# A change to a kernel

A Trainium2 kernel in raw Bass. Each change is traced through the code before it is run; then its result is given, and at the end why.

## The inputs

From the reference program:

~~~python
D_MODEL = 2048
BATCH = 1
SEQ = 256
DEPTH = 1
GMLP_WIDTH = 1024
GMLP_GROUPS = 8
GMLP_GROUP_DIM = GMLP_WIDTH // GMLP_GROUPS
CHUNK = 128
ATTN_HEADS = 8
HEAD_DIM = 128
ATTN_WIDTH = ATTN_HEADS * HEAD_DIM
Q_LORA_RANK = 512
IDX_HEADS = 16
IDX_HEAD_DIM = 64
IDX_ROPE_DIM = 32
INDEX_TOPK = 256
QUERY_BLOCK = 128
ROPE_THETA = 10000.0
FFN_HIDDEN = -(-8 * D_MODEL // (3 * 256)) * 256
N_MOD = 6
NORM_EPS = 1e-6
COL_UV = 0
COL_QLAT = COL_UV + 2 * GMLP_WIDTH
COL_K = COL_QLAT + Q_LORA_RANK
COL_V = COL_K + ATTN_WIDTH
COL_KIDX = COL_V + ATTN_WIDTH
COL_IDXW = COL_KIDX + IDX_HEAD_DIM
COL_GATE = COL_IDXW + IDX_HEADS
IN_COLS = COL_GATE + 2 * D_MODEL
DEPTH_2 = 2
N_A_LAYERS = DEPTH_2 // 2
N_B_LAYERS = DEPTH_2 - N_A_LAYERS
RMS_EPS = 1e-6
E_A = D_MODEL
POOL_WINDOWS = (2, 4, 8, 16)
N_POOL_GROUPS = len(POOL_WINDOWS)
POOL_GROUP_DIM = E_A // N_POOL_GROUPS
HEADS_PER_GROUP = D_MODEL // HEAD_DIM
DILATED_PAIRS = ((128, 1), (512, 4), (2048, 16))
NEG_INF = -1e30
def setup_inputs(seed=0):
    out = dict(first_inputs(seed))
    for name, value in second_inputs(seed + 1).items():
        if name != "x":
            out[name + "_2"] = value
    return out
def setup_inputs(seed=0):
    import zlib
    import numpy as np
    out = dict(_drawn_inputs(seed))
    spreads = {}
    factors = {'gmlp_ln_b': 8.0, 'kidx_ln_b': 5.438, 'norm_kv_2': 3.58, 'norm_b_2': 3.432}
    for name, (base, spread) in spreads.items():
        noise = np.random.default_rng([zlib.crc32(name.encode()), seed]).standard_normal(out[name].shape)
        drawn = base * np.exp(spread * noise) if base else spread * noise
        out[name] = __import__('jax').numpy.asarray(drawn.astype(out[name].dtype))
    for name, factor in factors.items():
        out[name] = (out[name] * factor).astype(out[name].dtype)
    return out
~~~

## The kernel

This version passes the check below. Parts that the changes do not touch are left out, as marked.

~~~python
from contextlib import ExitStack, contextmanager
import numpy as np
import concourse.bass as bass
from concourse import mybir
F32 = mybir.dt.float32
F32R = mybir.dt.float32r
BF16 = mybir.dt.bfloat16
ALU = mybir.AluOpType
ACT = mybir.ActivationFunctionType
AX_X = mybir.AxisListType.X
P = 128
TT = 2
T = TT * P
D = 2048
KD = D // P
N = 512
UNIT = 1024
RING = 4
# ... lines 19 to 23 left out
FFN = 5632
FT = FFN // N
# ... lines 26 to 28 left out
EPS = 1e-6
# ... lines 30 to 33 left out
START_BLOCKS = 8
LATE_BLOCKS = 16
# ... lines 36 to 41 left out
GATE_M, SCALE_F, SHIFT_F, GATE_F = (4 * (START_BLOCKS + 4 * i) for i in range(4))
A_UNITS = 4 * 19 + 8 + 8 * 8 + 4 * 8 + 4 * 8 + FT * 16 + 4 * (FK // 2) + 4 * 20 + 3 * 32
# ... lines 44 to 52 left out
MERGE0, OUT0, FFN0 = GATES0 + 64, GATES0 + 96, GATES0 + 128
# ... lines 54 to 57 left out
assert HEAD_AT[-1] + 5 < TURN0
FFN_MOD = 5
def spaced(first, units, n):
    return [first + i * units // n for i in range(n)]
LATE = spaced(GATES0 + 20, 44, 44) + spaced(MERGE0, 32, 30) + spaced(OUT0, 24, 22) + spaced(FFN0 + 8, 64, 32)
LATE_WIDE = LATE_BLOCKS // 2
assert len(LATE) == len(set(LATE)) == LATE_WIDE * KD and LATE == sorted(LATE)
START_AT = {q * PHASE + kt: (q + 1, kt) for q in range(QUARTERS - 1) for kt in range(KD)}
START_SLOTS, LATE_SLOTS = 6, 4
RING_LATE = (LATE_WIDE - 2) * KD
assert LATE[RING_LATE - 1] < FFN0 <= LATE[RING_LATE]
MODS = {unit: 1 for unit in LATE[RING_LATE:]}
LATE_SUMS = [LATE[b * KD + KD - 1] + 3 * half for b in range(LATE_WIDE) for half in range(2)]
TAKES = [unit + 5 for unit in LATE_SUMS]
RING_MODS = START_UNITS + RING_LATE
STREAM = RING_MODS + 2 * KD + A_UNITS
NARROW = [q * PHASE + PHASE - 1 for q in range(QUARTERS - 1)] + [KIDX3]
TILES_BEFORE_GATES = (QUARTERS - 1) * PARTS + 12
TILES_BEFORE_MERGE = TILES_BEFORE_GATES + 8
TILES_BEFORE_OUT_A = TILES_BEFORE_MERGE + 8 + 4 + 2 * FT + 4 + 8
TILES_BEFORE_OUT_B = TILES_BEFORE_OUT_A + 4 + 8 + HEADS2 + 4
KX_COPIED = KD // 2 + 1
KEYS_COPIED = KX_COPIED + 2, KX_COPIED + 2 + 1 + 2
COPIES_BEFORE_K2 = KEYS_COPIED[1] + 8 + HEADS1
class Counts:
    def __init__(self):
        self.n, self.turn, self.steps = {}, None, {}
    def at(self, name, div=1):
        n = self.n.get(name, 0) // div
        step = self.steps.get(name, 0)
        if self.turn is None or not step:
            return n
        assert step % div == 0
        return self.turn * (step // div) + n
    def up(self, name, k=1, div=1):
        self.n[name] = self.n.get(name, 0) + k
        return self.at(name, div)
    def slot(self, name, ring):
        assert self.turn is None or self.steps.get(name, 0) % ring == 0, name
        return self.n.get(name, 0) % ring
    @contextmanager
    def loop(self, engine, turns, **steps):
        first = dict(self.n)
# ... lines 101 to 105 left out
        done = {k: v - first.get(k, 0) for k, v in self.n.items() if v != first.get(k, 0)}
        assert done == steps, (done, steps)
        for k, s in steps.items():
            self.n[k] = first.get(k, 0) + turns * s
def two_blocks(nc, x_in, fm_in, row_in, table_in, mask1_in, mask2_in, pool_in, ws_in, kidx_in,
               wa, wb, wc, out):
    with ExitStack() as ctx:
        def sem(name):
            return ctx.enter_context(nc.semaphore(name))
        top = [nc.sbuf_base + 127 & ~127]
        def sb(name, shape, dt=F32, at=None):
            size = int(np.prod(shape[1:])) * (2 if dt == BF16 else 4)
            if at is None:
                at = top[0] + 31 & ~31
                top[0] = at + size
            return nc.alloc_sbuf_tensor_at(name, shape, dt, offset=at)
        raw = sb("raw", [P, RING, UNIT])
        hi = sb("hi", [P, RING, UNIT], F32R)
        lo = sb("lo", [P, RING, UNIT], F32R)
        x_at = top[0]
        x = sb("x", [P, TT, D])
        tok_at = top[0]
        tok = sb("tok", [P, 2, TT, N])
        junk_x = sb("junk_x", [P, TT, D], BF16, at=tok_at)
        junk = sb("junk", [P, TT, N], BF16)
        ident = sb("ident", [P, P])
        fm = sb("fm", [P, FM_COLS])
        modfm = sb("modfm", [P, 96])
        fA = sb("fA", [P, KD])
        fG = sb("fG", [P, KD])
        ropeC = sb("ropeC", [P, TT, HD])
        ropeS = sb("ropeS", [P, TT, HD])
        iropeC = sb("iropeC", [P, TT, IROPE])
        iropeS = sb("iropeS", [P, TT, IROPE])
        ones = sb("ones", [P, 1])
        ssq = sb("ssq", [P, TT])
        ssqp = sb("ssqp", [P, TT, 4])
# ... lines 143 to 148 stand in the diff
        esum = sb("esum", [P, TT])
        resum = sb("resum", [P, TT])
        best8 = sb("best8", [P, TT, 8])
        sgt = sb("sgt", [P, TT, N])
        h_at = top[0]
        Hh = sb("Hh", [P, KD, T], F32R)
        Hl = sb("Hl", [P, KD, T], F32R)
        free = top[0]
        KB = 1024
# ... lines 158 to 163 left out
        mergedh = sb("mergedh", [P, KD, T], F32R, at=free)
        mergedl = sb("mergedl", [P, KD, T], F32R, at=free + 16 * KB)
        sg_at = free + 32 * KB
        sg = sb("sg", [P, TT, 2 * D], at=sg_at)
        xn = sb("xn", [P, TT, D], at=sg_at)
# ... lines 169 to 175 left out
        mix = sb("mix", [P, TT, D], at=sg_at)
# ... lines 177 to 179 left out
        gm1 = sb("gm1", [P, D], at=sg_at + 16 * KB)
# ... lines 181 to 228 left out
        acc = ctx.enter_context(nc.psum_tensor("acc", [P, 4, N], F32))
# ... lines 230 to 237 left out
        raw_loaded = [sem(f"raw_loaded{i}") for i in range(RING)]
# ... lines 239 to 243 left out
        unit_split = sem("unit_split")
        hi_ready = sem("hi_ready")
        unit_used = sem("unit_used")
        acc_free = [sem(f"acc_free{i}") for i in range(4)]
# ... lines 248 to 259 left out
        ssq_ready = sem("ssq_ready")
# ... lines 261 to 269 left out
        idx_ready = sem("idx_ready")
        relu_ready = sem("relu_ready")
        relu_read = sem("relu_read")
        s_ready = sem("s_ready")
        att_ready = sem("att_ready")
        exp_ready = sem("exp_ready")
        p_ready = sem("p_ready")
        o_ready = sem("o_ready")
        gmlp_ready = sem("gmlp_ready")
# ... lines 279 to 286 stand in the diff
        def cols(start, n):
            return bass.ds(start, n) if not isinstance(start, int) else slice(start, start + n)
        def vec(name, k, n=1):
            return fm[:, cols(k + FM[name], n)]
        def late_sums(block):
            if block >= LATE_WIDE - 2:
                return (macc_end, macc_tok)[block % 2][:]
            return macc[:, block % 2, :]
        def part_at(part, tt):
# ... lines 296 to 302 left out
        def _(sp):
            sp.dma_start(fm[:], fm_in).then_inc(fm_loaded, 16)
            c = Counts()
            def load(src):
                s = c.slot("unit", RING)
                if c.n.get("unit", 0) >= RING:
                    sp.wait_ge(unit_split, c.at("unit") - (RING - 1))
                sp.dma_start(raw[:, s, 0:src.shape[-1]], src).then_inc(raw_loaded[s], 16)
# ... lines 311 to 315 left out
            def load_late(i):
                if i == 0:
                    sp.wait_ge(unit_used, RING + Q3B + 2)
# ... lines 319 to 348 left out
        def _(pool):
            pool.memset(ones[:], 1.0).then_inc(memory_set, 1)
# ... lines 351 to 355 left out
        def _(act):
            c = Counts()
            def split(units, n_wide=UNIT):
                for _ in range(units):
                    n = 4 * 80 if c.n.get("unit", 0) in NARROW else n_wide
                    c.up("raw", MODS.get(c.n.get("unit", 0), 0))
                    r, s = c.slot("raw", RING), c.slot("unit", RING)
                    act.wait_ge(raw_loaded[r], c.at("raw", RING) * 16 + 16)
                    c.up("raw")
                    act.wait_ge(unit_used, c.at("unit") + 1)
                    act.activation(hi[:, s, 0:n], raw[:, r, 0:n], ACT.Copy).then_inc(hi_ready, 1)
                    c.up("unit")
            def split_to(unit, n=UNIT):
                split(unit - c.n.get("unit", 0), n)
            def tile_done(ahead=RING):
                act.wait_ge(unit_used, c.at("unit") + (RING - ahead))
            def root():
                act.wait_ge(var_ready, c.up("var"))
                act.activation(std[:], var[:], ACT.Sqrt).then_inc(std_ready, 1)
            def take_hi(dst, k, b, gain=None, last=True):
                if gain is None:
                    ins = act.activation(dst[:, cols(k, 2), :], tb[:, b, :].rearrange("p (k t) -> p k t", k=2), ACT.Copy)
                else:
                    for j in range(2):
                        ins = act.activation(dst[:, cols(k + j, 1), :], tb[:, b:b + 1, j * T:(j + 1) * T], ACT.Copy,
                                             scale=gain(j))
# ... lines 382 to 387 left out
            def copy_tile(dst, k):
                for b in range(2):
                    act.wait_ge(tr_copy, c.up("copy"))
                    act.activation(dst[:, cols(k + 2 * b, 2), :], tb[:, b, :].rearrange("p (k t) -> p k t", k=2),
                                   ACT.Copy).then_inc(tb_free[b], 1)
            def read_out(dst_of, pair, func=ACT.Copy, scaled=False):
                for tt in range(TT):
                    ins = act.activation(dst_of(tt), acc[:, 2 * pair + tt, :], func,
                                         scale=rstd[:, tt:tt + 1] if scaled else 1.0)
                    ins.then_inc(acc_free[2 * pair + tt], 1)
            def square_tile(pair, col):
                tile_done(3)
                for tt in range(TT):
                    act.activation(junk[:, tt, :], acc[:, 2 * pair + tt, :], ACT.Square,
                                   accum_out=ssqp[:, tt, cols(col, 1)]).then_inc(evac, 1)
            def spread_rows(dst, banks=(2, 2, 2, 2)):
                for q, b in enumerate(banks):
                    act.wait_ge(row_ready, c.up("row"))
                    act.activation(dst[:, q * N:(q + 1) * N], tb[:, b, :], ACT.Copy).then_inc(tb_free[b], 1)
            def square_x():
                for i in range(2):
                    n = slice(i * D // 2, (i + 1) * D // 2)
                    for tt in range(TT):
                        act.wait_ge(x_ready, c.up("x"))
                        ins = act.activation(junk_x[:, tt, n], x[:, tt, n], ACT.Square, accum_out=ssqp[:, tt, i:i + 1])
                ins.then_inc(ssq_ready, 1)
            def finished(unit):
                act.wait_ge(unit_used, RING + unit + 1)
            def put_by(part):
                finished(2 + 2 * part + 1)
                for tt in range(TT):
                    b = 2 * (part % 2) + tt
                    act.activation(part_at(part, tt), acc[:, b, :], ACT.Copy).then_inc(acc_free[b], 1)
            def scale_in(q):
                act.wait_ge(fa_ready, q + 1)
                for k in range(4 * q, 4 * q + 4):
                    shift = 8 * q + 4 + k % 4
                    ins = act.activation(Hh[:, k, :] if q == 0 else xnT[:, k, :], xnT[:, k, :], ACT.Identity,
                                         scale=fA[:, k:k + 1], bias=modfm[:, shift:shift + 1])
# ... lines 427 to 436 left out
            ins.then_inc(ssq_ready, 1)
            root()
            act.wait_ge(rstd_ready, 1)
            for tt in range(TT):
                act.activation(xn[:, tt, :], x[:, tt, :], ACT.Copy, scale=rstd[:, tt:tt + 1]).then_inc(xn_ready, 1)
# ... lines 442 to 472 left out
            ins.then_inc(ssq_ready, 1)
# ... lines 474 to 476 left out
            act.activation(kxT[0:80, :], tb[0:80, 2, 0:T], ACT.Copy).then_inc(tb_free[2], 1)
            split_to(K3B)
            act.wait_ge(tr_copy, c.up("copy"))
            act.activation(kx[:], tb[:, 2, 0:TT * 80].rearrange("p (t n) -> p t n", t=TT), ACT.Copy).then_inc(tb_free[2], 1)
# ... lines 481 to 489 left out
            act.activation(kT2[64:128, 1, :], tb[64:128, 2, 0:T], ACT.Copy).then_inc(tb_free[2], 1)
# ... lines 491 to 501 left out
            for i in range(IH):
# ... lines 503 to 520 left out
                if i == 12:
                    root()
            for upto in range(GATES0 + 10, MERGE0 + 6):
# ... lines 524 to 527 left out
                if since_exp == 0 and 0 <= exp_of < HEADS1:
                    for tt, at in ((0, slice(T, T + P)), (1, slice(0, T))):
                        act.wait_ge(att_ready, c.up("att"))
                        ins = act.activation(att1[:, at], att1[:, at], ACT.Exp, bias=nmax[:, tt:tt + 1],
                                             accum_out=esum[:, tt:tt + 1])
                    ins.then_inc(exp_ready, 1)
                if since_turn == 0 and 0 <= turn_of < HEADS1:
                    act.wait_ge(tr_copy, c.up("copy"))
                    act.activation(pt1[:], tb[:, 1, 0:384], ACT.Copy).then_inc(tb_free[1], 1)
                if 0 <= upto - TURN0 - 4 < 6:
                    act.wait_ge(tr_split, c.up("split"))
                    take_hi(Hh, 2 * (upto - TURN0 - 4), (upto - TURN0) % 2)
                if upto >= MERGE0 + 4:
                    act.wait_ge(tr_split, c.up("split"))
                    take_hi(Hh, 12 + 2 * (upto - MERGE0 - 4), upto % 2)
                if since == 0 and n >= 0:
                    finished(GATES0 + 8 * n + 7)
                    read_out(lambda tt: sg[:, tt, n * N:(n + 1) * N], n % 2, ACT.Sigmoid)
            for j in range(4):
                split_to(MERGE0 + 8 * j + 14)
                take_hi_tile(mergedh, j * 4)
            for q in range(4):
# ... lines 550 to 580 stand in the diff
            spread_rows(gm2, (2, 3, 2, 3))
            for t in range(4):
                split(FK // 2 - 1)
                square_tile(t % 2, t)
                if t < 3:
                    split(1)
            root()
            split(1)
            act.wait_ge(x_ready, c.at("x") + 2 * TT)
            for k in range(KD // 2):
                act.wait_ge(tr_split, c.up("split"))
                take_hi(Hh, 2 * k, k % 4, lambda j: vec("norm_a", 2 * k + j))
            act.dma_start(poolM[:], pool_in).then_inc(pool_loaded, 16)
            act.dma_start(mask2[:], mask2_in).then_inc(mask_loaded, 16)
            square_x()
            root()
            act.wait_ge(rstd_ready, c.at("var"))
            with c.loop(act, 4, unit=20, raw=20, split=4) as g:
                split(8)
                tile_done()
                read_out(lambda tt: u[:, tt, :], 0, scaled=True)
# ... lines 602 to 607 left out
                read_out(lambda tt: sgt[:, tt, :], 1, ACT.Silu, scaled=True)
                split(4)
                take_hi_tile(zh, g * 4, lambda j: vec("scale_a", g * 4 + j))
            c.n["acc0"] = c.n["acc1"] = TILES_BEFORE_OUT_A // 2
            with c.loop(act, 2, unit=16, raw=16, split=4, acc0=1, acc1=1) as i:
                for e in range(2):
                    split(8)
                    n = c.up(f"acc{e}")
                    for tt in range(TT):
                        act.wait_ge(acc_free[2 * e + tt], n + 1)
# ... lines 618 to 627 left out
            act.wait_ge(rstd_ready, c.at("var"))
# ... lines 629 to 636 left out
            def attention(now=W, ahead=W):
# ... lines 638 to 643 left out
                for tt, at in ((1, slice(0, NG * T)), (0, slice(NG * T, NG * (T + P)))):
                    act.wait_ge(att_ready, c.up("att"))
                    ins = act.activation(att2[:, at], att2[:, at], ACT.Exp, bias=nmax[:, tt:tt + 1],
                                         accum_out=esum[:, tt:tt + 1])
# ... lines 648 to 650 left out
                act.activation(pt2[:], tb[:, 3, 0:384], ACT.Copy).then_inc(tb_free[3], 1)
# ... lines 652 to 666 left out
            for i in range(4):
                split(8 if i < 3 else 4)
                n = c.up(f"acc{i % 2}")
                for tt in range(TT):
                    act.wait_ge(acc_free[2 * (i % 2) + tt], n + 1)
# ... lines 672 to 675 left out
        def _(dve):
            c = Counts()
            def chain(ins):
                ins.then_inc(dve_chain, 1)
                dve.wait_ge(dve_chain, c.up("chain"))
            def split(units, n_wide=UNIT):
                for _ in range(units):
                    n = 4 * 80 if c.n.get("unit", 0) in NARROW else n_wide
                    if c.n.get("unit", 0) in TAKES:
                        add_up_block()
                    if c.n.get("unit", 0) in START_AT:
                        start_unit(*START_AT[c.n.get("unit", 0)])
                    if c.n.get("unit", 0) in LATE:
                        late_unit(LATE.index(c.n["unit"]))
                    r, s = c.slot("raw", RING), c.slot("unit", RING)
                    dve.wait_ge(hi_ready, c.up("unit"))
                    dve.tensor_tensor(lo[:, s, 0:n], raw[:, r, 0:n], hi[:, s, 0:n].bitcast(F32), ALU.subtract)\
                        .then_inc(unit_split, 1)
                    c.up("raw")
            def split_to(unit, n=UNIT):
                split(unit - c.n.get("unit", 0), n)
            def tile_done(ahead=RING):
                dve.wait_ge(unit_used, c.at("unit") + (RING - ahead))
            def late_unit(i):
# ... lines 700 to 705 left out
                else:
                    if block < LATE_WIDE - 2:
                        dve.wait_ge(mod_used, START_UNITS + i)
                    else:
                        dve.wait_ge(unit_split, c.n["late"])
# ... lines 711 to 714 left out
                else:
                    s = c.slot("raw", RING)
                    dve.wait_ge(raw_loaded[s], c.at("raw", RING) * 16 + 16)
# ... lines 718 to 724 left out
                else:
                    ins.then_inc(unit_split, 1)
                    c.n["late"] = c.up("raw")
            def add_up_block():
                dve.wait_ge(mod_read, c.at("took") + (QUARTERS + 2 + 1))
                dve.tensor_reduce(modfm[:, cols(c.at("took") * 4 + START_BLOCKS * 4, 4)],
                                  tb[:, 3, :].rearrange("p (q s) -> p q s", q=4), AX_X, ALU.add).then_inc(mod_taken, 1)
                c.up("took")
            def add_bias(start, n):
                dve.wait_ge(mod_taken, c.at("took") + QUARTERS)
                chain(dve.tensor_tensor(modfm[:, start:start + n], modfm[:, start:start + n], vec("b_mod", start, n), ALU.add))
            def gated_gain(gate, gain):
                dve.tensor_tensor(fG[:], modfm[:, gate:gate + KD], vec(gain, 0, KD), ALU.mult).then_inc(gate_ready, 1)
            def inverse_root():
                dve.wait_ge(std_ready, c.up("std"))
                dve.reciprocal(rstd[:], std[:]).then_inc(rstd_ready, 1)
                dve.wait_ge(rstd_ready, c.n["std"])
            def rms(n):
                dve.tensor_scalar(var[:], ssq[:], 1.0 / n, EPS, ALU.mult, ALU.add).then_inc(var_ready, 1)
                inverse_root()
            def sum_squares(parts=4):
                chain(dve.tensor_reduce(ssq[:], ssqp[:, :, 0:parts], AX_X, ALU.add))
# ... lines 747 to 757 left out
            def rotate(pair, dst, heads, dim, half, cos, sin, width=N, src=None):
# ... lines 759 to 761 left out
                for tt in range(TT):
# ... lines 763 to 770 left out
                    if src is None:
                        ins.then_inc(acc_free[2 * pair + tt], 1)
# ... lines 773 to 788 left out
            def take_lo_tile(dst, src_hi, k, gain=None, banks=(0, 1)):
                for i, b in enumerate(banks):
                    dve.wait_ge(tr_hi, c.up("hi"))
# ... lines 792 to 818 left out
            def start_input(q):
                dve.wait_ge(mod_read, 2 + q + 1)
                m, k = q * 8, q * 4
                dve.tensor_tensor(modfm[:, m:m + 8], tb[:, 3, m:m + 8], vec("b_mod", m, 8), ALU.add).then_inc(mod_taken, 1)
                dve.wait_ge(mod_taken, q + 1)
                dve.scalar_tensor_tensor(fA[:, k:k + 4], modfm[:, m:m + 4], 1.0, vec("g_pre_mix", k, 4),
                                         ALU.add, ALU.mult).then_inc(fa_ready, 1)
# ... lines 826 to 837 left out
            for kt in range(KD):
                start_unit(0, kt)
                if kt == 4:
                    dve.wait_ge(ssq_ready, c.up("ssq"))
# ... lines 842 to 846 left out
            def add_part(q, part, pair, last):
                dve.wait_ge(unit_used, RING + last + 1)
                for tt in range(TT):
                    dve.wait_ge(acc_free[2 * (part % 2) + tt], part // 2 + 2)
                    dve.tensor_tensor(part_at(part, tt), acc[:, 2 * pair + tt, :], part_at(part, tt), ALU.add)                        .then_inc(acc_free[2 * pair + tt], 1)
# ... lines 852 to 867 left out
            dve.wait_ge(ssq_ready, c.up("ssq"))
# ... lines 869 to 874 left out
            for tt in range(TT):
                dve.wait_ge(acc_free[tt], (QUARTERS - 1) * PARTS // 2 + 2)
# ... lines 877 to 902 left out
            for tt in range(TT):
                dve.wait_ge(acc_free[tt], (QUARTERS - 1) * PARTS // 2 + 3)
# ... lines 905 to 916 left out
            def add_uv(part):
                last = UV3 + 4 * (part - 4) + 1
                add_part(QUARTERS - 1, part, 1, last)
                dve.wait_ge(acc_free[3], TILES_BEFORE_GATES // 2 - 4 + part - 3 + 1)
                dve.sem_inc(uv_summed, 1)
# ... lines 922 to 926 left out
            for i in range(IH):
# ... lines 928 to 942 left out
                dve.scalar_tensor_tensor(score[:, keys[tt]], rl[:, tt, w:2 * w], weight(1), score[:, keys[tt]],
                                         ALU.mult, ALU.add).then_inc(relu_read, 1)
# ... lines 945 to 1009 left out
            for k in range(6):
                split_to(TURN0 + k + 5)
                dve.wait_ge(tr_hi, c.up("hi"))
                take_lo(Hl, Hh, 2 * k, k % 2)
            def merge_a(j):
                split_to(MERGE0 + 8 * j + 7)
                tile_done(3)
                for tt in range(TT):
                    dve.tensor_tensor(tok[:, j % 2, tt, :], acc[:, tt, :], sg[:, tt, cols(j * N, N)], ALU.mult)\
                        .then_inc(acc_free[tt], 1)
            def merge_b(j):
                split_to(MERGE0 + 8 * j + 11)
                tile_done(3)
                for tt in range(TT):
                    dve.tensor_tensor(sgt[:, tt, :], acc[:, 2 + tt, :], sg[:, tt, cols(j * N + D, N)], ALU.mult)\
                        .then_inc(acc_free[2 + tt], 1)
                for tt in range(TT):
                    dve.wait_ge(acc_free[2 + tt], j + (TILES_BEFORE_MERGE // 2 + 2))
                    ins = dve.tensor_tensor(tok[:, j % 2, tt, :], tok[:, j % 2, tt, :], sgt[:, tt, :], ALU.add)
                ins.then_inc(tok_ready, 1)
                split_to(MERGE0 + 8 * j + 14)
                take_lo_tile(mergedl, mergedh, j * 4)
            for k in range(2):
                split_to(MERGE0 + k + 5)
                dve.wait_ge(tr_hi, c.up("hi"))
                take_lo(Hl, Hh, 12 + 2 * k, k)
            add_bias(GATE_M, KD)
# ... lines 1037 to 1040 left out
            def gated_tile(dst, gains, pair, col):
                for tt in range(TT):
                    dve.wait_ge(evac, c.up("evac"))
                    dve.tensor_tensor(dst[:, tt, cols(col, N)], acc[:, 2 * pair + tt, :], gains[:, cols(col, N)], ALU.mult)\
                        .then_inc(acc_free[2 * pair + tt], 1)
            def add_normed(src):
                sum_squares()
                rms(D)
                for n in (slice(0, D // 2), slice(D // 2, D)):
# ... lines 1050 to 1070 stand in the diff
                    kt = 2 * k + j
                    ins = dve.tensor_scalar(sgt[:, k % 2, j * T:(j + 1) * T], tb[:, k % 4, j * T:(j + 1) * T], fA[:, kt:kt + 1],
                                            modfm[:, SHIFT_F + kt:SHIFT_F + kt + 1], ALU.mult, ALU.add)
# ... lines 1074 to 1086 stand in the diff
            with c.loop(dve, FT - FFN_MOD, unit=16, raw=16, hi=2) as n:
                hidden(n + FFN_MOD)
            split(FK // 2 - 1)
            for t in range(4):
                gated_tile(fmix, gm2, t % 2, t * N)
                if t < 3:
                    split(FK // 2)
            add_normed(fmix)
            split(1)
            for k in range(KD // 2):
                dve.wait_ge(tr_hi, c.up("hi"))
                take_lo(Hl, Hh, 2 * k, k % 4, lambda j: vec("norm_a", 2 * k + j))
            dve.wait_ge(ssq_ready, c.up("ssq"))
            sum_squares(2)
            rms(D)
            with c.loop(dve, 4, unit=20, raw=20, hi=4) as g:
# ... lines 1103 to 1110 left out
                take_lo_tile(zl, zh, g * 4, lambda j: vec("scale_a", g * 4 + j))
            with c.loop(dve, 2, unit=16, raw=16, hi=4) as i:
                for e in range(2):
# ... lines 1114 to 1116 left out
                    for tt in range(TT):
                        dve.tensor_tensor(tok[:, e, tt, :], acc[:, 2 * e + tt, :], x[:, tt, cols(t * N, N)], ALU.add)\
                            .then_inc(acc_free[2 * e + tt], 1)
                    for b in range(2):
                        k = t * 4 + 2 * b
                        dve.wait_ge(tr_hi, c.up("hi"))
# ... lines 1123 to 1181 left out
            for i in range(4):
# ... lines 1183 to 1186 left out
                for tt in range(TT):
                    dve.wait_ge(acc_free[2 * (i % 2) + tt], (TILES_BEFORE_OUT_B - 4 + i) // 2 + 2)
# ... lines 1189 to 1191 left out
            for i in range(4):
                split(8 if i < 3 else 4)
                tile_done(RING if i < 3 else 0)
                for tt in range(TT):
                    xt = x[:, tt, i * N:(i + 1) * N]
                    dve.tensor_tensor(xt, acc[:, 2 * (i % 2) + tt, :], xt, ALU.add).then_inc(acc_free[2 * (i % 2) + tt], 1)
# ... lines 1198 to 1201 left out
            for tt in range(TT):
                for q in range(4):
                    xt = x[:, tt, q * N:(q + 1) * N]
                    dve.scalar_tensor_tensor(xt, xt, rstd[:, tt:tt + 1], tb[:, q, :], ALU.mult, ALU.mult).then_inc(out_ready, 1)
        @block.tensor
        def _(pe):
            c = Counts()
            pe.sem_inc(unit_used, RING)
            pe.sem_inc(mod_read, 2)
            for b in range(4):
                pe.sem_inc(acc_free[b], 1)
                pe.sem_inc(tb_free[b], 1)
            def products(dst, h, l, k, s, kts, n, first, last):
                for i in range(kts):
                    for tt in range(TT):
                        a, b = h[:, k + i, tt * P:(tt + 1) * P], l[:, k + i, tt * P:(tt + 1) * P]
                        w = slice(i * n, (i + 1) * n)
                        pe.matmul(dst(tt), a, hi[:, s, w], start=first and i == 0, stop=False)
                        pe.matmul(dst(tt), a, lo[:, s, w], start=False, stop=False)
                        mm = pe.matmul(dst(tt), b, hi[:, s, w], start=False, stop=last and i == kts - 1)
                mm.then_inc(unit_used, 1)
            def open_tile(pair, n=N):
                for tt in range(TT):
                    pe.wait_ge(acc_free[2 * pair + tt], c.at(f"acc{pair}") + 1)
                c.up(f"acc{pair}")
                return lambda tt: acc[:, 2 * pair + tt, 0:n]
            def unit(dst, h, l, k, kts, n, first, last):
                s, u = c.slot("unit", RING), c.n.get("unit", 0)
                c.up("raw", 1 + MODS.get(u, 0))
                c.up("unit")
                pe.wait_ge(unit_split, c.at("raw"))
                products(dst, h, l, k, s, kts, n, first, last)
                if u in LATE_SUMS:
                    late_sum(LATE_SUMS.index(u))
            def tile(h, l, pair, units, n=N, kts=2, k=0, dst=None, before={}, after={}):
                if dst is None:
                    dst = open_tile(pair, n)
                for i in range(units):
                    if i in before:
                        before[i]()
# ... lines 1242 to 1247 stand in the diff
            def taken(*banks):
                for b in banks:
                    pe.wait_ge(tb_free[b], c.at(f"tb{b}") + 1)
            def fill(b):
                taken(b)
                c.up(f"tb{b}")
            def transpose_pair(src, b, done):
                fill(b)
# ... lines 1256 to 1262 left out
            def transpose_tok(slot, done):
                transpose_tile(lambda tt: tok[:, slot, tt, :], done)
            def turned(slot, done=tr_copy):
                pe.wait_ge(tok_ready, c.up("tok"))
                transpose_tok(slot, done)
            def late_sum(block):
                if block == 0:
                    pe.wait_ge(relu_ready, IH)
                if block // 2 < LATE_WIDE - 2:
# ... lines 1272 to 1296 left out
            pe.wait_ge(xn_ready, TT)
# ... lines 1298 to 1302 left out
            def index_unit(q):
# ... lines 1304 to 1306 left out
                pe.wait_ge(unit_split, c.at("raw"))
                for i in range(4):
# ... lines 1309 to 1312 left out
                    mm = pe.matmul(tb[0:80, 2, 0:T], hi[:, s, w], Hl[:, k, :], start=False, stop=last)
                mm.then_inc(unit_used, 1)
# ... lines 1315 to 1422 left out
            def turn_y(k):
# ... lines 1424 to 1430 left out
                split_y.append((tb_free[k % 2], c.at(f"tb{k % 2}") + 1))
            for n in range(HEADS1):
                tile(Hh, Hl, n % 2, 8, after={i: (lambda u=GATES0 + 8 * n + i: after_gate(u)) for i in range(8)})
# ... lines 1434 to 1439 left out
                ins.then_inc(row_ready, 1)
            def when_split(units):
                return {j: (lambda j=j: pe.wait_ge(*units[j])) for j in range(len(units))}
            split_now = lambda: taken(0, 1)
            tile(Hh, Hl, 0, 4, before=when_split(split_y[0:4]), after={0: lambda: turn_y(6), 1: lambda: turn_y(7)})
            tile(Hh, Hl, 1, 4, k=8, before=when_split(split_y[4:8]))
            for j in range(1, 4):
                tile(Hh, Hl, 0, 4, after={2: lambda: turned((j - 1) % 2, tr_split)})
# ... lines 1448 to 1469 stand in the diff
            with c.loop(pe, FT - FFN_MOD, unit=16, raw=16, acc0=1, acc1=1, tb0=1, tb1=1):
                next_hidden()
            def last_hidden():
                read_out(1)
                transpose_tok(0, tr_split)
                pe.wait_ge(gate_ready, 2)
                spread(lambda j: fG[:, j:j + 1], lambda q: 2 + q % 2)
            for t in range(4):
                if t == 0:
                    tile(hidh, hidl, 0, FK // 2, before={FK // 2 - 2: split_now}, after={1: last_hidden})
                else:
                    tile(hidh, hidl, t % 2, FK // 2)
            pe.wait_ge(mod_taken, c.at("late") + QUARTERS)
# ... lines 1483 to 1489 stand in the diff
                def pooled():
                    pe.wait_ge(pool_loaded, 16)
                    read_out(0)
                    for b in range(2):
                        fill(2 + b)
                        for j in range(2):
                            us = lambda s: u[:, s, (2 * b + j) * P:(2 * b + j + 1) * P]
                            m = lambda at, n: poolM[:, cols(g, 1), at:at + n].rearrange("p a t -> p (a t)")
# ... lines 1498 to 1504 left out
                tile(Hh, Hl, 0, 8, before=before, after=after)
                tile(Hh, Hl, 1, 8, after={1: pooled})
                tile(ph, pl, None, 4, kts=1, dst=lambda tt: tb[:, 2 + tt, :], before={0: group_banks})
# ... lines 1508 to 1510 left out
            pooling_group(0, before=when_split(split_by))
            with c.loop(pe, 3, unit=20, raw=20, acc0=1, acc1=1, tb0=1, tb1=1, tb2=2, tb3=2) as g:
                pooling_group(g + 1, after={1: last_group})
            with c.loop(pe, 2, unit=16, raw=16, acc0=1, acc1=1, tb0=2, tb1=2):
                for e in range(2):
                    def last_tile():
                        taken(2, 3)
                        read_out(1 - e)
                        transpose_tok(1 - e, tr_split)
                    tile(zh, zl, e, 8, before={6: split_now}, after={1: last_tile})
            def last_out():
                read_out(1)
# ... lines 1523 to 1599 left out
def _layout(a):
# ... lines 1601 to 1644 left out
    stream, at, first = [wmod[0:RING_MODS], wa[0:min(MODS)]], RING_MODS, min(MODS)
    for unit in sorted(MODS):
        stream += [wa[first:unit], wmod[at:at + 1]]
        at, first = at + 1, unit
# ... lines 1649 to 1657 left out
def kernel(**inputs):
# ... lines 1659 to 1662 left out
    for name, v in zip(_INS, _layout({k: np.asarray(v) for k, v in inputs.items()})):
        arrays[f"in_{name}_dram"] = v
        args.append(nc.dram_tensor(f"in_{name}_dram", v.shape, mybir.dt.from_np(v.dtype), kind="ExternalInput").ap())
# ... lines 1666 to 1669 left out
~~~

## The check

Each version is built for the chip and then run in the instruction-level simulator with its race detector on. The run must end, and the outputs must be finite and agree with the reference within bounds. A version can fail by a data race, a semaphore race, a deadlock, NaN or inf, wrong values, a read of memory that it has not written, or a refusal by the build. The simulator fills memory that was never written with NaN and refuses most reads of bytes that still belong to an earlier tile.

## Change 1, to the kernel above

~~~diff
--- before.py
+++ after.py
@@ -143,6 +143,7 @@
         var = sb("var", [P, TT])
         std = sb("std", [P, TT])
         rstd = sb("rstd", [P, TT])
+        rstd2 = sb("rstd2", [P, TT])
         stats = sb("stats", [P, TT, 2, 6])
         mv = sb("mv", [P, TT, 2])
         nmax = sb("nmax", [P, TT])
@@ -279,8 +280,15 @@
         v_normed = sem("v_normed")
         y_ready = sem("y_ready")
         x_ready = sem("x_ready")
+        x2_ready = sem("x2_ready")
+        xs_ready = sem("xs_ready")
         xn_ready = sem("xn_ready")
         fa_ready = sem("fa_ready")
+        half_done = sem("half_done")
+        half_squared = sem("half_squared")
+        half_std = sem("half_std")
+        half_rstd = sem("half_rstd")
+        base_ready = sem("base_ready")
         out_ready = sem("out_ready")
         dve_chain = sem("dve_chain")
         stored = sem("stored")
@@ -550,31 +558,72 @@
                 split_to(OUT0 + 7 + q)
                 act.wait_ge(row_ready, c.up("row"))
                 act.activation(gm1[:, q * N:(q + 1) * N], tb[:, 2, :], ACT.Copy).then_inc(tb_free[2], 1)
-            for t in range(4):
+            for t in range(3):
                 split_to(OUT0 + 8 * t + 11)
                 square_tile(t % 2, t)
+                if t == 0:
+                    act.activation(best8[:, 0, 0:1], ones[:], ACT.Sqrt)
                 if t == 1:
                     split_to(OUT0 + 25)
                     act.wait_ge(mod_used, START_UNITS + RING_LATE)
                     act.dma_start(x[:], x_in).then_inc(x_loaded, 16)
-            root()
-            split(1)
-            square_x()
-            root()
-            for k in range(KD // 2):
+            split_to(FFN0)
+            def half_root(tt):
+                act.wait_ge(half_squared, c.at("squared"))
+                act.wait_ge(base_ready, c.up("base"))
+                act.activation(std[:, tt:tt + 1], ssqp[:, tt, 3:4], ACT.Sqrt, scale=1.0 / D, bias=var[:, tt:tt + 1])\
+                    .then_inc(half_std, 1)
+            def chunk(i):
+                return slice(i * N, (i + 1) * N)
+            c.n["base"] = -1
+            for tt in range(TT):
+                if tt == 0:
+                    act.wait_ge(half_done, c.up("half"))
+                else:
+                    finished(FFN0 - 1)
+                act.activation(junk[:, tt, :], acc[:, 2 + tt, :], ACT.Square, accum_out=ssqp[:, tt, 3:4]).then_inc(half_squared, 1)
+                c.up("squared")
+                c.n["base"] += 1 - tt
+                half_root(tt)
+                split(1)
+                for i in range(4):
+                    act.wait_ge(x2_ready, c.up("x2"))
+                    act.activation(junk_x[:, tt, chunk(i)], x[:, tt, chunk(i)], ACT.Square, accum_out=ssqp[:, tt, i:i + 1])\
+                        .then_inc(half_squared, 1)
+                    c.up("squared")
+                half_root(tt)
+                if tt == 0:
+                    split(1)
+            def take_scaled(k):
                 act.wait_ge(tr_split, c.up("split"))
                 for j in range(2):
                     ins = act.activation(Hh[:, 2 * k + j, :], tb[:, k % 4, j * T:(j + 1) * T], ACT.Identity,
                                          scale=fA[:, 2 * k + j:2 * k + j + 1],
                                          bias=modfm[:, SHIFT_F + 2 * k + j:SHIFT_F + 2 * k + j + 1])
                 ins.then_inc(tr_hi, 1)
-            def hidden(n):
-                split(8)
+            def scale_x(i):
+                for tt in range(TT):
+                    ins = act.activation(mix[:, tt, chunk(i)], x[:, tt, chunk(i)], ACT.Copy, scale=rstd2[:, tt:tt + 1])
+                ins.then_inc(xs_ready, 1)
+            for k in range(3):
+                take_scaled(k)
+            act.wait_ge(half_rstd, 2 * TT)
+            scale_x(2)
+            split(1)
+            take_scaled(3)
+            split(1)
+            scale_x(3)
+            for k in range(4, KD // 2):
+                take_scaled(k)
+                split(1)
+            def hidden(n, first=8):
+                split(first)
                 tile_done()
                 read_out(lambda tt: sgt[:, tt, :], 0, ACT.Silu)
                 split(8)
                 take_hi_tile(hidh, n * 4)
-            for n in range(FFN_MOD):
+            hidden(0, FFN0 + 12 - c.n["unit"])
+            for n in range(1, FFN_MOD):
                 hidden(n)
             with c.loop(act, FT - FFN_MOD, unit=16, raw=16, split=2) as n:
                 hidden(n + FFN_MOD)
@@ -1050,21 +1099,42 @@
                     for tt in range(TT):
                         dve.scalar_tensor_tensor(x[:, tt, n], src[:, tt, n], rstd[:, tt:tt + 1], x[:, tt, n], ALU.mult, ALU.add)\
                             .then_inc(x_ready, 1)
-            for t in range(4):
+            for t in range(3):
                 split_to(OUT0 + 8 * t + 11)
-                if t == 3:
-                    add_bias(SCALE_F, 2 * KD)
-                    dve.scalar_tensor_tensor(fA[:], modfm[:, SCALE_F:SCALE_F + KD], 1.0, vec("g_pre_ffn", 0, KD), ALU.add, ALU.mult)
                 gated_tile(mix, gm1, t % 2, t * N)
+            split_to(FFN0)
+            add_bias(SCALE_F, 2 * KD)
+            dve.scalar_tensor_tensor(fA[:], modfm[:, SCALE_F:SCALE_F + KD], 1.0, vec("g_pre_ffn", 0, KD), ALU.add, ALU.mult)
+            chain(dve.tensor_reduce(ssq[:], ssqp[:, :, 0:3], AX_X, ALU.add))
+            dve.tensor_scalar(var[:], ssq[:], 1.0 / D, EPS, ALU.mult, ALU.add).then_inc(base_ready, 1)
             dve.wait_ge(x_loaded, 2 * 16)
-            add_normed(mix)
-            split(1)
-            dve.wait_ge(ssq_ready, c.up("ssq"))
-            sum_squares(2)
-            rms(D)
-            for n in (slice(0, D // 2), slice(D // 2, D)):
-                for tt in range(TT):
-                    dve.tensor_scalar(mix[:, tt, n], x[:, tt, n], rstd[:, tt:tt + 1], None, ALU.mult).then_inc(xn_ready, 1)
+            def half_inverse(dst, tt):
+                dve.wait_ge(half_std, c.up("half_std"))
+                dve.reciprocal(dst[:, tt:tt + 1], std[:, tt:tt + 1]).then_inc(half_rstd, 1)
+                dve.wait_ge(half_rstd, c.n["half_std"])
+            def chunk(i):
+                return slice(i * N, (i + 1) * N)
+            for tt in range(TT):
+                if tt == 0:
+                    dve.wait_ge(half_done, c.up("half"))
+                else:
+                    dve.wait_ge(unit_used, RING + FFN0)
+                chain(dve.tensor_tensor(mix[:, tt, 3 * N:], acc[:, 2 + tt, :], gm1[:, 3 * N:], ALU.mult))
+                half_inverse(rstd, tt)
+                dve.sem_inc(acc_free[2 + tt], 1)
+                for i in range(4):
+                    dve.scalar_tensor_tensor(x[:, tt, chunk(i)], mix[:, tt, chunk(i)], rstd[:, tt:tt + 1], x[:, tt, chunk(i)],
+                                             ALU.mult, ALU.add).then_inc(x2_ready, 1)
+                if tt == 0:
+                    split(1)
+                dve.wait_ge(half_squared, c.up("squared", 4))
+                chain(dve.tensor_reduce(ssq[:, tt:tt + 1], ssqp[:, tt, 0:3], AX_X, ALU.add))
+                dve.tensor_scalar(var[:, tt:tt + 1], ssq[:, tt:tt + 1], 1.0 / D, EPS, ALU.mult, ALU.add).then_inc(base_ready, 1)
+                c.up("squared")
+                half_inverse(rstd2, tt)
+                for i in range(2):
+                    dve.tensor_scalar(mix[:, tt, chunk(i)], x[:, tt, chunk(i)], rstd2[:, tt:tt + 1], None, ALU.mult)\
+                        .then_inc(xn_ready, 1)
             for k in range(KD // 2):
                 dve.wait_ge(tr_hi, c.up("hi"))
                 for j in range(2):
@@ -1074,13 +1144,15 @@
                 chain(ins)
                 dve.tensor_tensor(Hl[:, 2 * k:2 * k + 2, :], sgt[:, k % 2, :].rearrange("p (k t) -> p k t", k=2),
                                   Hh[:, 2 * k:2 * k + 2, :].bitcast(F32), ALU.subtract).then_inc(tb_free[k % 4], 1)
-            def hidden(n):
-                split(16)
+                split(1)
+            def hidden(n, units=16):
+                split(units)
                 tile_done()
                 for tt in range(TT):
                     dve.tensor_tensor(tok[:, 0, tt, :], acc[:, 2 + tt, :], sgt[:, tt, :], ALU.mult).then_inc(acc_free[2 + tt], 1)
                 take_lo_tile(hidl, hidh, n * 4)
-            for n in range(FFN_MOD):
+            hidden(0, FFN0 + 20 - c.n["unit"])
+            for n in range(1, FFN_MOD):
                 hidden(n)
             add_bias(GATE_F, KD)
             gated_gain(GATE_F, "g_post_ffn")
@@ -1242,6 +1314,28 @@
                     unit(dst, h, l, k + kts * i, kts, n, i == 0, i == units - 1)
                     if i in after:
                         after[i]()
+            def tile_by_halves(h, l, pair, units):
+                dst = open_tile(pair)
+                for i in range(units - RING):
+                    unit(dst, h, l, 2 * i, 2, N, i == 0, False)
+                held = []
+                for i in range(units - RING, units):
+                    held.append((i, c.slot("unit", RING), c.up("raw")))
+                    c.up("unit")
+                for tt in range(TT):
+                    for i, s, split in held:
+                        if tt == 0:
+                            pe.wait_ge(unit_split, split)
+                        for j in range(2):
+                            a, b = h[:, 2 * i + j, tt * P:(tt + 1) * P], l[:, 2 * i + j, tt * P:(tt + 1) * P]
+                            w = slice(j * N, (j + 1) * N)
+                            pe.matmul(dst(tt), a, hi[:, s, w], start=False, stop=False)
+                            pe.matmul(dst(tt), a, lo[:, s, w], start=False, stop=False)
+                            mm = pe.matmul(dst(tt), b, hi[:, s, w], start=False, stop=i == units - 1 and j == 1)
+                        if tt == TT - 1:
+                            mm.then_inc(unit_used, 1)
+                    if tt == 0:
+                        mm.then_inc(half_done, 1)
             def read_out(pair):
                 for tt in range(TT):
                     pe.wait_ge(acc_free[2 * pair + tt], c.at(f"acc{pair}") + 1)
@@ -1448,22 +1542,34 @@
                 tile(Hh, Hl, 1, 4, k=8)
             hooks = {q + 3: (lambda q=q: spread_gate_m(q)) for q in range(4)}
             hooks[2] = lambda: turned(1, tr_split)
-            for t in range(4):
+            for t in range(3):
                 tile(mergedh, mergedl, t % 2, 8, before={6: split_now} if t == 0 else {}, after=hooks if t == 0 else {})
+            assert LATE_SUMS[2 * (LATE_WIDE - 2) - 1] < FFN0 - RING
+            tile_by_halves(mergedh, mergedl, 1, 8)
+            def keep_warm(bank, n, h, l):
+                for _ in range(n):
+                    pe.matmul(acc[:, bank, :], h[:, 0, 0:P], l[:, 0:2, :].rearrange("p k t -> p (k t)"), start=True, stop=True)
+            read_out(0)
+            keep_warm(0, 20, mergedh, mergedl)
             pe.wait_ge(mod_taken, c.at("late") + QUARTERS)
             split_by = []
-            for k in range(KD // 2):
-                if k % 4 == 0:
-                    pe.wait_ge(xn_ready, TT + TT * (k // 4 + 1))
+            def turn_x(k):
+                if k < 4:
+                    pe.wait_ge(xn_ready, TT + (3 if k < 2 else 4))
+                else:
+                    pe.wait_ge(xs_ready, 1 if k < 6 else 2)
                 transpose_pair(lambda tt, j: mix[:, tt, (2 * k + j) * P:(2 * k + j + 1) * P], k % 4, tr_split)
                 split_by.append((tb_free[k % 4], c.at(f"tb{k % 4}") + 1))
+            for k in range(3):
+                turn_x(k)
             def next_hidden():
                 def hidden():
                     read_out(1)
                     transpose_tok(0, tr_split)
                 tile(Hh, Hl, 0, 8, after={1: hidden})
                 tile(Hh, Hl, 1, 8)
-            tile(Hh, Hl, 0, 8, before=when_split(split_by))
+            tile(Hh, Hl, 0, 8, before={k: (lambda k=k: pe.wait_ge(*split_by[k])) for k in range(KD // 2)},
+                 after={k: (lambda k=k: turn_x(k + 3)) for k in range(KD // 2 - 3)})
             tile(Hh, Hl, 1, 8)
             for n in range(FFN_MOD - 1):
                 next_hidden()
@@ -1483,7 +1589,7 @@
             split_by = []
             for k in range(KD // 2):
                 if k % 4 == 0:
-                    pe.wait_ge(x_ready, 2 * TT + TT * (k // 4 + 1))
+                    pe.wait_ge(x_ready, TT * (k // 4 + 1))
                 transpose_pair(lambda tt, j: x[:, tt, (2 * k + j) * P:(2 * k + j + 1) * P], k % 4, tr_split)
                 split_by.append((tb_free[k % 4], c.at(f"tb{k % 4}") + 1))
             def pooling_group(g, before={}, after={}):
~~~

### Trace

1. The diff in order.
- Buffers: adds `rstd2` [P, TT], 8 bytes of growth.
- Semaphores: adds `x2_ready`, `xs_ready`, `half_done`, `half_squared`, `half_std`, `half_rstd`, `base_ready`.
- ACT: out tiles 0..2 keep `square_tile`; a `Sqrt` into `best8` is added; tile 3 is handled per token half (banks 2, 3) with `half_root`, `chunk` squares, `take_scaled`, `scale_x`; first `hidden` gets a computed unit count.
- DVE: `base_ready` value from `ssqp[:, :, 0:3]`, then a per-half loop over `mix`, `x`, `var`, `rstd`, `rstd2`; one `split(1)` per k afterwards; first `hidden` gets a computed count.
- PE: `tile_by_halves`, `keep_warm` on bank 0, `turn_x` interleaved with the first FFN tile.
- PE, second block: the `x_ready` wait falls by 2*TT.

2. PE `tile_by_halves(mergedh, mergedl, 1, 8)`. Units 0..3 run normally; units 4..7 are FFN0-4..FFN0-1, held in four ring slots. The tt=0 pass waits on `unit_split` for each, writes bank 2, and `mm.then_inc(half_done, 1)` fires at its end. The tt=1 pass writes bank 3 and increments `unit_used` four times. Could holding four slots starve ACT? For unit FFN0, ACT needs `unit_used` >= FFN0+1, which is the release of unit FFN0-4 given the initial RING. PE does that without waiting on ACT's later work, so this closes. Accumulation: `start=i == 0` only in unit 0 on each bank, the rest `start=False`, so no zero region is cleared twice.

3. Does the late-sum hook get lost in the held units? The added `assert LATE_SUMS[2 * (LATE_WIDE - 2) - 1] < FFN0 - RING` covers the blocks before FFN0, and a wide block in the MODS range starts at FFN0 or later. Closed.

4. ACT `best8[:, 0, 0:1]` write from `ones[:]`: the operand is SBUF, one column, legal. Earlier users of `best8` on DVE come before the `unit_split` increments that ACT's progress depends on through `unit_used`. The direct wait on `memory_set` is in left-out lines. Nothing printed contradicts the order.

5. Base value on DVE. The three gated tiles wait on `evac`, so `ssqp` columns 0..2 are written before `chain(dve.tensor_reduce(ssq[:], ssqp[:, :, 0:3], ...))`. Then `var` is written with `.then_inc(base_ready, 1)`: `base_ready` = 1.

6. Half tt=0, first root. ACT waits `half_done` >= 1, squares bank 2 into `ssqp[:, 0, 3:4]`, `half_squared` = 1, and `c.up("squared")` gives 1. The base counter: `c.n["base"] = -1`, then `c.n["base"] += 1 - tt` gives 0. `half_root(0)` waits `half_squared` >= 1 and `base_ready` >= `c.up("base")` = 1. Met by step 5. `std[:, 0:1]` is written, `half_std` = 1. DVE waits `half_std` >= 1, writes `rstd[:, 0:1]`, `half_rstd` = 1, and releases `acc_free[2]` after both readers are finished.

7. Half tt=0, chunks. DVE updates x chunks 0..3, `x2_ready` 1..4. ACT squares each, `half_squared` 2..5. Is the column 3 rewrite safe? The `Sqrt` that read it precedes `half_std`, which gates `rstd` and thereby `x2_ready`; closed. DVE waits `half_squared` >= `c.up("squared", 4)` = 4, meaning bank square plus chunks 0..2, exactly the columns in `ssqp[:, tt, 0:3]`. It writes `var[:, 0:1]` and `base_ready` = 2. Its counter goes to 5.

8. Half tt=0, second root. ACT waits `half_squared` >= 5 and `base_ready` >= `c.up("base")` = 2. Met. `half_std` = 2; DVE writes `rstd2[:, 0:1]`, `half_rstd` = 2, then scales `mix` chunks 0 and 1 (`xn_ready` +2).

9. Half tt=1, first root. ACT passes `finished(FFN0 - 1)`, squares bank 3, `half_squared` = 6. Is the base counter brought back? `c.n["base"] += 1 - tt` with tt=1 adds 0, so it stays 2, and `half_root(1)` calls `c.up("base")`, giving 3. `c.at` returns the plain count outside a loop (`self.turn is None`). So ACT waits `base_ready` >= 3.

10. Who gives the third increment? `base_ready` is created by this diff and incremented in two DVE lines: the one before the loop, and the one inside the per-half loop. After half 0 its value is 2. The in-loop increment of half 1 lies after `half_inverse(rstd, 1)`, which does `dve.wait_ge(half_std, c.up("half_std"))` = 3. The third `half_std` comes only from ACT's `half_root(1)`, stopped at `base_ready` >= 3. The in-loop increment also lies after the wait `half_squared` >= 9 (5 + 4), and ACT has given 6. ACT waits for DVE and DVE for ACT: a cycle on every schedule. The total also disagrees: DVE gives three increments in all, while ACT's last root would ask for 4.

11. Could PE break it? PE runs `read_out(0)`, `keep_warm`, then `turn_x(0)` waits `xn_ready` >= TT + 3 = 5. It holds TT + 2 = 4 after half 0, so PE stops too. It never increments `base_ready` or `half_std`.

12. Bank sharing. For tt=0, ACT's `Square` and DVE's `tensor_tensor` both read bank 2 after `half_done` >= 1, with no order between them; for tt=1 both read bank 3. The earlier code ordered DVE by `evac`. PSUM, as the Trainium skill has it, counts two engines on one bank and quadrant as a collision even when both only read. This happens before step 10 in time. Neither access writes, so whether the race detector objects is not settled by the printed lines.

13. Remaining places. `scale_x` waits `half_rstd` >= 4: two per half, four in total, consistent. `x_ready`: `add_normed(mix)` no longer increments it, so PE's TT*(k//4+1) and ACT's `c.at("x") + 2 * TT` = 4 fit. `keep_warm` writes bank 0 after `read_out(0)` has waited for its release, and the same engine later opens it.

14. Weighing. Certain fault: at half 1 ACT wants `base_ready` 3 while the value stays 2, and DVE, needed for the third, waits for ACT's third `half_std`. The possible rival is the unordered read pair on bank 2, which is read against read. The forecast is a deadlock.

Verdict before the run: it deadlocks (chance of passing: 3 in 100).

### Result

The version failed with a data race.

~~~text
PsumBankConflict: PSUM bank conflict (core 0): Activation READ(acc) and the earlier DVE READ(acc) both use PSUM bank 2, partitions 0-31, and nothing orders them: the earlier instruction is DVE instruction #725 and engine Activation is only synchronized with DVE instructions through #720.
Prior Instruction I-5616 : DVE TensorTensor wait:S[half_done]>=1 out=[dt.float32@mix_98_set+1536:[[4096, 128], [1, 512]]] in=[dt.float32@acc_set+1024:[[2048, 128], [1, 512]], dt.float32@gm1_101_set+1536:[[2048, 128], [1, 512]]] op=AluOpType.mult  update:S[dve_chain]++1
Current Instruction I-2005 : ACT Activation wait:S[half_done]>=1 out=[dt.bfloat16@junk_55_set:[[1024, 128], [1, 512]], dt.float32@ssqp_67_set+3:[[8, 128], [1, 1]]] in=[dt.float32@acc_set+1024:[[2048, 128], [1, 512]], 0, 1, 0] func=ActivationFunctionType.Square  update:S[half_squared]++1
~~~

## Trying a fix

Step 12 found the message's fault: I-2005's `Square` and DVE I-5616's multiply read bank 2 after the same `half_done`; bank 3 repeats it. DVE should wait for each half's first `half_squared`. Step 10's `base_ready` cycle stands behind it, so ACT's base must restart at `tt`.

~~~diff
--- before.py
+++ after.py
@@ -576,5 +576,4 @@
             def chunk(i):
                 return slice(i * N, (i + 1) * N)
-            c.n["base"] = -1
             for tt in range(TT):
                 if tt == 0:
@@ -584,5 +583,5 @@
                 act.activation(junk[:, tt, :], acc[:, 2 + tt, :], ACT.Square, accum_out=ssqp[:, tt, 3:4]).then_inc(half_squared, 1)
                 c.up("squared")
-                c.n["base"] += 1 - tt
+                c.n["base"] = tt
                 half_root(tt)
                 split(1)
@@ -1120,4 +1119,5 @@
                 else:
                     dve.wait_ge(unit_used, RING + FFN0)
+                dve.wait_ge(half_squared, c.at("squared") + 1)
                 chain(dve.tensor_tensor(mix[:, tt, 3 * N:], acc[:, 2 + tt, :], gm1[:, 3 * N:], ALU.mult))
                 half_inverse(rstd, tt)
~~~

DVE now waits for `half_squared` 1 and 6, the bank squares, which need nothing from that half's DVE work, so no cycle arises. ACT's roots ask `base_ready` for 1, 2, 2, 3, and DVE gives three increments, the third before the last root. The unit totals reach FFN0+12 and FFN0+20 as before. The remaining risk is a further fault hidden after half 1, in the interleaved turns or in left-out lines; a pass is likelier. Chance of passing: 83 in 100.

The patched version passed the check.

The patched version passed, so the bank reads are ordered and no cycle stops the run; it was not run on a chip. Both faults are cured. What is given up is the freedom of DVE's product to overlap ACT's `Square` in each half. The two `base` edits and the new wait were tested only together, so the run alone proves neither.

## Why change 1 failed

The deciding rule is in the message and in the Trainium skill's PSUM page: two engines on one bank and quadrant must be ordered, reads against reads included. Before the change `gated_tile` waited for `evac`, which each Square raised on completing.

The second fault's rule: a wait may not ask for a count whose increment lies, in the other engine's order, behind a wait that only a later instruction of this engine can meet. Half 1's first root needs only the base written before the loop.

A chip would be exposed to the pair too. The page measured overlapping ScalarE and VectorE reads of one bank and quadrant giving `PSUM_COLLISION` and mostly wrong data. Overlap is likely in half 0, since one increment frees both; not run.

The trace in hindsight. Step 12 found the exact pair but closed wrongly: "Neither access writes, so whether the race detector objects is not settled by the printed lines." The page that the step cites counts reads against reads as a collision, and the check runs with its race detector on, so the unordered pair should have been taken as a fault. Step 12 also noted that the pair comes before step 10 in time, yet step 14 demoted it to a "possible rival" and ranked the later deadlock first.

The deadlock of steps 9 and 10 holds on recount: ACT's roots ask `base_ready` for 1, 2, 3 and 4, while the third increment needs the third `half_std`. No run showed it, because the race stopped the first run and the patched version mends both. There the roots ask for 1, 2, 2 and 3, which DVE's three increments meet.

Step 1's "8 bytes of growth" is only the size of `rstd2` in a partition. `sb` starts each buffer at a multiple of 32, so the buffers after it move by 32 bytes.

To carry over. When a change lets two engines use one PSUM bank and quadrant, as ACT and DVE do here after the same PE increment, look for a wait that orders the two accesses, because they conflict even when both only read. Rank such a pair by when it is met, ahead of a certain deadlock that comes later.
